# A change to a kernel

A Trainium2 kernel in raw Bass. Each change is traced through the code before it is run; then its result is given, and at the end why.

## The inputs

From the reference program:

~~~python
D_MODEL = 1024
BATCH = 1
SEQ = 512
DEPTH = 1
DA_HEADS = 4
DA_HEAD_DIM = 64
DA_V_DIM = 2 * DA_HEAD_DIM
DA_QK_WIDTH = DA_HEADS * 2 * DA_HEAD_DIM
DA_WIDTH = DA_HEADS * DA_V_DIM
Q_BLOCK = 128
HB_HEADS = 4
HB_HEAD_DIM = 64
HB_WIDTH = HB_HEADS * HB_HEAD_DIM
MAX_NEG_LOGIT = 80.0
GC_HEADS = 4
GC_KEY_DIM = 32
GC_VAL_DIM = 64
GC_KEY_WIDTH = GC_HEADS * GC_KEY_DIM
GC_WIDTH = GC_HEADS * GC_VAL_DIM
GC_GATE_RANK = 16
GC_GATE_NORMALIZER = 16.0
CHUNK = 64
N_BRANCH = 3
D_FF = 4 * D_MODEL
N_MOD = 6
EPS = 1e-6
IN_SIZES = (DA_QK_WIDTH, DA_QK_WIDTH, DA_WIDTH,
            HB_WIDTH, HB_WIDTH, HB_WIDTH, HB_WIDTH, HB_WIDTH,
            GC_KEY_WIDTH, GC_KEY_WIDTH, GC_WIDTH, GC_WIDTH,
            GC_GATE_RANK, GC_GATE_RANK,
            N_BRANCH * D_MODEL)
D_IN = (2 * DA_QK_WIDTH + DA_WIDTH + 5 * HB_WIDTH + 2 * GC_KEY_WIDTH + 2 * GC_WIDTH
        + 2 * GC_GATE_RANK + N_BRANCH * D_MODEL)
DEPTH_2 = 2
N_MIXERS = 2
N_ATTN_LAYERS = (DEPTH_2 + 1) // 2
def setup_inputs(seed=0):
    out = dict(first_inputs(seed))
    for name, value in second_inputs(seed + 1).items():
        if name != "x":
            out[name + "_2"] = value
    return out
def setup_inputs(seed=0):
    import zlib
    import numpy as np
    out = dict(_drawn_inputs(seed))
    spreads = {}
    factors = {'diff_lambda': 2.667,
     'diff_subln_g': 3.711,
     'hgrn_norm_g': 6.04,
     'gla_gate_b': 8.0,
     'gla_norm_g': 7.155,
     'sgu_ln_g_2': 3.682,
     'sgu_ln_b_2': 21.902,
     'ffn_conv_b_2': 3.491,
     'sgu_b_s_2': 4.88}
    for name, (base, spread) in spreads.items():
        noise = np.random.default_rng([zlib.crc32(name.encode()), seed]).standard_normal(out[name].shape)
        drawn = base * np.exp(spread * noise) if base else spread * noise
        out[name] = __import__('jax').numpy.asarray(drawn.astype(out[name].dtype))
    for name, factor in factors.items():
        out[name] = (out[name] * factor).astype(out[name].dtype)
    return out
~~~

## The kernel

This version passes the check below. Parts that the changes do not touch are left out, as marked.

~~~python
import math
import concourse.bass as bass
from concourse import mybir
F32 = mybir.dt.float32
F32R = mybir.dt.float32r
U8 = mybir.dt.uint8
ALU = mybir.AluOpType
ACT = mybir.ActivationFunctionType
AX = mybir.AxisListType.X
ADD, SUB, MUL, MAX, MIN = ALU.add, ALU.subtract, ALU.mult, ALU.max, ALU.min
T = 512
EPS = 1e-6
LAM_INIT = 0.2
KB = 1024
# ... lines 15 to 46 left out
ROUNDS = rounds()
WHOLE = [[s[:3] for s in r if s[3] == (6 if s[0] == "q" else 2)] for r in [[]] + ROUNDS]
# ... lines 49 to 122 left out
VOFF = {}
# ... lines 124 to 131 left out
class Events:
# ... lines 133 to 138 left out
    def up(self, name, *events, by=1):
        n = self.count[name] = self.count.get(name, 0) + by
        if self.counting:
            for event in events:
                assert event not in self.value, event
                self.value[event] = (name, n)
        return self.sem(name), by
    def at(self, event):
        if event is None or self.counting:
            return None, 0
        return self.value[event]
# ... lines 150 to 152 left out
    def wait_ge(self, name, n):
        if name is not None and self.seen.get(name, 0) < n:
            self.e.wait_ge(self.ev.sem(name), n)
            self.seen[name] = n
# ... lines 157 to 165 left out
    at = [(start + gap * i, s, i, step) for s, (steps, (start, gap)) in enumerate(streams) for i, step in enumerate(steps)]
# ... lines 167 to 170 left out
        self.at = {}
# ... lines 172 to 191 left out
        at = self.at
# ... lines 193 to 210 left out
    def place(self):
        at, four, six, seven = self.at, [0, 1, 2, 3], list(range(6)), list(range(7))
        self.take(four, (at["cqk", 0], 0), (at["cqk", 0], 1), (at["lr", 0], 0))
        for d, (tag, n) in enumerate(DENSE):
            if d == 9:
                self.turn = 0
            self.take([0, 3, 6] if d < 9 else [3, 6], (at[tag, n], 0), (at[tag, n], 1))
        self.turn = 0
        self.take(seven, *[(at["up", j], m, g) for j in range(4) for m in range(2) for g in range(3)])
        self.turn = 0
        self.take([3, 4, 5, 6, 0, 1, 2], *[(at["out", j], m) for j in range(2) for m in range(4)])
        self.turn = 0
        self.take(four, *[("tail", "out", k, hf) for hf in range(2) for k in range(8)])
        self.turn = 0
        self.unit, seen = {}, {}
        tags = {"mlp": "w1", "f0": "fi", "f1": "fi", "sgu": "su"}
        for name in ("mlp", "f0", "sgu", "f1"):
            for kind, p, n in STEPS[name]:
                tag = tags[name] if kind == "in" else "dn"
                self.unit[name, kind, p, n] = at[tag, seen.get(tag, 0)]
                seen[tag] = seen.get(tag, 0) + 1
        def stage(name, first, down):
            for kind, p, n in STEPS[name]:
                i = self.unit[name, kind, p, n]
                if kind == "in":
                    self.take(first, (i, 0), (i, 1))
                elif name == "mlp" or p + 1 < len(PIECES[name]):
                    self.take(down, *[(i, m) for m in range(4 if PIECES[name][p] == 4 else 2)])
            if name != "mlp":
                self.turn = 0
                self.take(four, *[("tail", name, k, hf) for hf in range(2) for k in range(8)])
                self.turn = 0
        stage("mlp", six, six)
        self.take(six, *[(at[t, 0], m) for t in ("k", "v") for m in range(2)])
        self.take([5, 6], *[(at["q", j], m) for j in range(4) for m in range(2)])
        self.take([5, 6], *[(at["wo", j], m) for j in range(2) for m in range(4)])
        self.turn = 0
        self.take(four, *[("tail", "attn", k, hf) for hf in range(2) for k in range(8)])
        self.turn = 0
        stage("f0", six, six)
        self.take(six + [7], *[(at["sv", 2 * j + 1], tb) for j in range(6) for tb in range(4)])
        self.turn = 0
        stage("sgu", four, four)
        stage("f1", six, six)
# ... lines 255 to 340 left out
def build(nc, wts, xt, vec, mixc, masks, distw, wst, bsr, out, spill):
    P = Plan()
    U, units, BANK = P.at, P.units, P.bank
    ev = Events(nc)
    up, at = ev.up, ev.at
    base = 16640
    lim = 229344
    def place(name, off, shape, dt=F32):
        n = 4
        for s in shape:
            n *= s
        assert base + off + n <= lim, (name, base + off + n)
        return nc.alloc_sbuf_tensor_at(name, [128] + list(shape), dt, offset=base + off)
# ... lines 354 to 367 left out
    HHI = place("HHI", o, [8, T], F32R); o += 16 * KB
    HLO = place("HLO", o, [8, T], F32R); o += 16 * KB
    RAW = [place(f"RAW{i}", o + 8 * KB * i, [2048]) for i in range(2)]; o += 16 * KB
# ... lines 371 to 373 left out
    SQ = place("SQ", o, [T]); o += 2 * KB
# ... lines 375 to 377 left out
    q0 = o
    PS = nc.alloc_psum_tensor("PS", [128, 8, T], F32)
    first = RAW + [place(f"FW{i}", q0 + 16 * KB + 8 * KB * i, [2048]) for i in range(6)]
    def v(name, j=0, n=1):
        a, w = VOFF[name]
        return V[:, a + j:a + j + n]
    ident, ones, bones = v("ident", 0, 128), v("ones", 0, 128), v("bones", 0, 128)
    H = [(HHI[:, k, :], HLO[:, k, :]) for k in range(8)]
# ... lines 386 to 426 left out
    RF = place("RF", q0 + 90 * KB, [T])
    LX = [place(f"LX{i}", q0 + (76 + 8 * i) * KB, [2048]) for i in range(2)]
    Q2 = place("Q2", q0, [8, T])
    K2 = place("K2", q0 + 16 * KB, [4, T])
    V2 = place("V2", q0 + 24 * KB, [4, 256])
    DW = place("DW", q0 + 28 * KB, [256])
    O2 = place("O2", q0 + 32 * KB, [8, 2, T], F32R)
# ... lines 434 to 439 stand in the diff
    US = [place(f"US{i}", q0 + 48 * KB + 4 * KB * i, [2, T], F32R) for i in range(4)]
    WS = place("WS", q0 + 64 * KB, [8, 128])
    RSB = place("RSB", q0 + 68 * KB, [8, 128])
    BSB = place("BSB", q0 + 72 * KB, [8, 128])
    UE = [place(f"UE{i}", q0 + 12 * KB * (i // 2) + 4 * KB * (i % 2), [2, T], F32R) for i in range(4)]
    QS = [SQ[:, 128 * i:128 * i + 128] for i in range(4)]
    xin = xt.rearrange("p (k t) -> p k t", k=8)
    xout = out.rearrange("p (k t) -> p k t", k=8)
    LEAN = [2.0 ** (2 * h - 1) for h in range(4)]
    spare = [(64, ("sum", "mix")), (16, ("w", U["out", 1])), (0, ("w", U["up", 3])), (32, ("w", U["wo", 1])), (0, ("logits2", 15)),
# ... lines 450 to 469 left out
    def keys(r, d):
# ... lines 471 to 514 left out
    def sync_program(q):
        e = q.e
        def load(i):
            nk, n = P.size(i)
            src = wts[P.off[i]:P.off[i] + 128 * nk * n].rearrange("(p n) -> p n", p=128)
            dst = first[i] if i < 8 else RAW[i % 2]
# ... lines 521 to 523 left out
            e.dma_start(dst[:, 0:nk * n], src).then_inc(*up(name, ("raw", i), by=16))
        for n in range(2):
            e.dma_start(X1[:, 4 * n:4 * n + 4, :], xin[:, 4 * n:4 * n + 4, :]).then_inc(*up(f"x{n}", ("x_in", n), by=16))
        for i in (0, 1, 2, 8, 3, 4, 5, 6, 9, 7):
            load(i)
        e.dma_start(LWT[:, :], mixc[:, NM:NM + LW]).then_inc(*up("lw", ("lw",), by=16))
        load(10)
        q.wait_ge(*at(("sum", "mix")))
        e.dma_start(MC[:, :], mixc[:, 0:NM]).then_inc(*up("mixc", ("mixc",), by=16))
        e.dma_start(MF[:, :], masks).then_inc(*up("masks", ("masks",), by=16))
# ... lines 534 to 541 left out
        def reload(j):
            for s in range(6):
# ... lines 544 to 551 left out
                e.dma_start(GT[j % 3][s][:, :], spill[8 * g + 2 * j + m]).then_inc(*up(f"gate{j % 3}{s}", ("gt", j, s), by=16))
        for step in P.steps:
            if step[0] == "evict" and step[2] == "gate":
# ... lines 555 to 557 left out
                e.dma_start(spill[8 * g + 2 * j + m], T0[2 + m][:, :]).then_inc(*up(f"spill{m}", ("spill", i, m), by=16))
# ... lines 559 to 568 left out
        for j in range(4):
# ... lines 570 to 572 left out
            else:
                a, b = 3 * j - 3, min(3 * j, 8)
                e.dma_start(X[:, a:b, :], xin[:, a:b, :]).then_inc(*up(f"x{j}", *[("x_again", k) for k in range(a, b)], by=16))
        def load_later(a):
            i = U["ada", 8 + a]
            q.wait_ge(*at(("raw_free", U["ada", 6 + a]) if a > 9 else ("merged", 3 + 2 * (a % 2))))
            src = wts[P.off[i]:P.off[i] + 128 * 2048].rearrange("(p n) -> p n", p=128)
            e.dma_start(LX[a % 2][:, :], src).then_inc(*up(f"later{a % 2}", ("raw", i), by=16))
# ... lines 581 to 587 left out
        for hf in range(2):
            for p in ((2, 0, 3, 1), (1, 2, 0, 3))[hf]:
                q.wait_ge(*at(("x_post", "f1", p, hf)))
                e.dma_start(pair_of(xout, p, hf), pair_of(X, p, hf)).then_inc(*up("out", ("out", p, hf), by=16))
        q.wait_ge(*at(("out", 3, 1)))
    def tensor_program(q):
# ... lines 594 to 599 left out
        def mm(o_, l, r, start, stop):
            return e.matmul(o_, l, r, start=start, stop=stop)
        def rows(b, i, c0, ks, xs, xk, start=True, stop=True):
            n = P.size(i)[1]
            for j, k in enumerate(ks):
# ... lines 605 to 611 left out
                last = stop and j == len(ks) - 1
# ... lines 613 to 616 left out
        def rows_nat(b, half, i, tb, ks, hk, start=True, stop=True):
            o_ = PS[:, b, half * 256:half * 256 + 256]
            for j, k in enumerate(ks):
# ... lines 620 to 627 left out
                last = stop and j == len(ks) - 1
# ... lines 629 to 632 left out
        def full(t, i, m, last=1):
            t.then_inc(*up("psum", ("t", i, m), *([("w", i)] if m == last else [])))
            holds(BANK[i, m], ("ev", i, m))
        def tiles(i, xs, xk, last=1):
            for m in range(last + 1):
                full(rows(BANK[i, m], i, 128 * m, range(len(xs)), xs, xk), i, m, last)
        def tiles_wide(i, xs, xk, last=1):
# ... lines 640 to 651 left out
        def sums_half(n, hf):
# ... lines 653 to 656 left out
            mm(PS[:, b, 0:256], ones, SS[:, 256:512], False, True).then_inc(*up("psum", ("sum", n, hf)))
            holds(b, ("post", n, 7, hf))
        def sum_whole(n, b, ss, last):
            free(b)
            q.wait_ge(*at(last))
            mm(PS[:, b, :], ones, ss, True, True).then_inc(*up("psum", ("sum", n)))
            holds(b, ("ln", n))
        def rows_half(b, hf, i, c0, ks, xs, xk, start=True, stop=True, alone=False):
            n = P.size(i)[1]
            ts = slice(256 * hf, 256 * hf + 256)
            for j, k in enumerate(ks):
# ... lines 668 to 675 left out
                last = stop and j == len(ks) - 1
# ... lines 677 to 809 left out
        def low_rank():
            q.wait_ge(*at(("lw",)))
            q.wait_ge(*at(("ev", U["lr", 0], 0)))
            for p in range(2):
                free(7 - p)
                r = slice(32 * p, 32 * p + 32)
                mm(PS[:, 7 - p, :], LWT[r, 128 * p:128 * p + 128], T0[2][r, :], True, True).then_inc(*up("psum", ("zc", p)))
# ... lines 817 to 908 left out
        def mean(kind, n):
# ... lines 910 to 912 left out
            mm(PS[:, cb, :], w_, tm, True, True).then_inc(*up("psum", ("mean", kind, n)))
# ... lines 914 to 948 left out
        for j in range(4):
            i = U["up", j]
            for m in range(2):
                for g, ks in enumerate(cuts):
# ... lines 953 to 965 left out
        def mlp_first(p, n):
            i = P.unit["mlp", "in", p, n]
            if i not in w1:
                tiles(i, H, hk("mlp"))
        stage("mlp", mlp_first, lambda p: [UP[p % 2][:, n] for n in range(8)], "up_lo")
        tiles_wide(U["k", 0], H, hk("attn"))
# ... lines 972 to 975 left out
        for tb in range(4):
            t = mm(PS[:, 7, tb:tb + 1], R[:, 128 * tb:128 * tb + 128], ident[:, 0:1], True, True)
# ... lines 978 to 980 left out
        sum_whole("fin", 7, SS[:, :], ("ss", "fin", 7))
        def logits2(u):
            k, g = u // 2, u // 4
            q.wait_ge(*at(("q2", k)))
            q.wait_ge(*at(("k2", 0)))
            q.wait_ge(*at(("k2", 1)) if g > 1 else (None, 0))
            free(0)
# ... lines 988 to 998 stand in the diff
        def turn2(u):
            S = S2[u % 2]
            q.wait_ge(*at(("weights2", u)))
            free(2)
            free(3)
            for part in range(2):
                for s in range(4):
                    if part or u % 2 or s > 1:
                        t = e.transpose(PS[:, 2 + part, 128 * s:128 * s + 128], S[:, s, 128 * part:128 * part + 128], ident)
# ... lines 1008 to 1010 left out
        def values2(u):
# ... lines 1012 to 1015 left out
            for nn in range(2):
                n = 2 * (u % 2) + nn
                for part, kb in ((0, n - 1), (1, n)):
                    for i in range(2):
                        if kb >= 0:
                            t = mm(PS[64 * i:64 * i + 64, 4, 128 * n:128 * n + 128], V2[:, kb, 64 * g:64 * g + 64],
                                   PT[:, 4 * part + 2 * nn + i, :], part == 0 or n == 0, part == 1)
# ... lines 1023 to 1025 left out
        o2 = [(O2[:, k, 0, :], O2[:, k, 1, :]) for k in range(8)]
        ok = [("o2", k) for k in range(8)]
        def rows2(tag, j, m, k):
            i = U[tag, j]
            xs, xk = (H, hk("attn")) if tag == "q" else (o2, ok)
            end = 6 if tag == "q" else 2
            t = rows(BANK[i, m], i, 128 * m, [k, k + 1], xs[k:k + 2], xk[k:k + 2], k == 0, k == end)
            if k == end:
# ... lines 1034 to 1040 stand in the diff
            if h < 15:
                logits2(h + 1)
            if h > 1:
                values2(h - 2)
            if h:
                turn2(h - 1)
            for s in ROUNDS[h]:
# ... lines 1048 to 1050 left out
        def ffn(before, name):
# ... lines 1052 to 1054 left out
            def first(p, n):
                i = P.unit[name, "in", p, n]
                if i not in ab:
                    tiles(i, H, hk(name))
            stage(name, first, lambda p: [UF[p % 2][:, n] for n in range(PIECES[name][p])], (name, "hid"))
        ffn("attn", "f0")
        def wide(p, tb, r, *hk):
# ... lines 1062 to 1067 left out
            cs = slice(512 * (r % 4), 512 * (r % 4) + 512)
            xh, xl = [x[:, 128 * tb:128 * tb + 128] for x in H[r]]
            mm(PS[:, b, :], xh, WH[u][:, cs], r == 0, False)
            mm(PS[:, b, :], xl, WH[u][:, cs], False, False)
            t = mm(PS[:, b, :], xh, WL[u][:, cs], False, r == 7)
# ... lines 1073 to 1131 left out
    def scalar_program(q):
        e = q.e
        def split(i, p):
            n = P.size(i)[0] * P.size(i)[1]
            cs = slice(n // 4 * p, n // 4 * (p + 1))
            if p == 0:
                q.wait_ge(*at(("raw", i)))
                q.wait_ge(*at(w_free(i)))
            e.activation(WH[i][:, cs], RAW[i % 2][:, cs], ACT.Copy).then_inc(*up("w_hi", ("w_hi", i, p)))
        def split_after(i):
            if P.after(i) is not None:
                for p in range(4):
                    split(P.after(i), p)
        def table():
            e.preload_act_table_set("natural_log_exp_and_others")
        def column(k):
            q.wait_ge(*at(("sc", "mix", k)))
            q.wait_ge(*at(("shift_out", k // 2)))
            e.activation(HHI[:, k, :], T0[k % 4][:, :], ACT.Identity, bias=shift["mix"](k)).then_inc(*up("h_hi", ("h_hi", "mix", k)))
        def row_out(n):
# ... lines 1152 to 1154 left out
            e.activation(ROW[n % 2], PS[:, 3 + n % 2, 0:256], ACT.Copy).then_inc(*up("a_norm", ("row_out", n)))
        def boundary(n):
            _, t1, nx, a, b = ends_of[n]
            def squares(hf, p):
# ... lines 1159 to 1165 left out
                dst = square_of(hf, p).rearrange("p (k t) -> p k t", k=2)
                e.activation(dst, pair_of(X if n == "out" else Y, p, hf), ACT.Square).then_inc(*up("a_norm", ("sqp", n, hf, p)))
            def root(hf):
                r = PS[:, ROOT[hf], 0:256]
                q.wait_ge(*at(("sum", n, hf)))
                e.activation(r, r, ACT.Ln, scale=1.0 / 1024, bias=EPSC[:, 0:1]).then_inc(*up("a_norm", ("ln", n, hf)))
                q.wait_ge(*at(("ln", n, hf)))
                e.activation(r, r, ACT.Exp, scale=-0.5).then_inc(*up("a_norm", ("root", n, hf)))
            def roots(hf):
                r, s = PS[:, ROOT[hf], 0:256], half(T0[3], hf)
                q.wait_ge(*at(("sum", n, hf)))
                e.activation(s, r, ACT.Ln, scale=1.0 / 1024, bias=EPSC[:, 0:1]).then_inc(*up("a_norm", ("ln", n, hf)))
# ... lines 1178 to 1181 left out
            def gained(hf, k):
                y = half(Y[:, k, :], hf)
                q.wait_ge(*at(("sq_last", k) if hf and k > 5 else ("sqp", n, hf, k // 2)))
                e.activation(y, y, ACT.Copy, scale=post[n](k)).then_inc(*up("a_norm", ("gained", hf, k)))
# ... lines 1186 to 1200 left out
            if nx is None:
# ... lines 1202 to 1205 left out
                for p in range(3):
                    q.wait_ge(*at(("y_tail", n, p, 1)))
                    dst = SQ[:, :] if p == 0 else PS[:, last_square[p], :]
                    e.activation(dst.rearrange("p (k t) -> p k t", k=2), pair_of(Y, p, 1), ACT.Square).then_inc(*up("a_norm", ("sqp", n, 1, p)))
# ... lines 1210 to 1245 left out
            if nx != "mlp":
                for k in range(8):
# ... lines 1248 to 1251 left out
                    dst = T0[1 + k % 2][:, :] if k else PS[:, 6, :]
                    e.activation(dst, X[:, k, :], ACT.Square).then_inc(*up("a_norm", ("sq2", nx, k)))
# ... lines 1254 to 1257 left out
            if nx != "mlp":
                q.wait_ge(*at(("sum", nx)))
                e.activation(R[:, :], PS[:, 6, :], ACT.Ln, scale=1.0 / 1024, bias=EPSC[:, 0:1]).then_inc(*up("a_norm", ("ln", nx)))
# ... lines 1261 to 1277 left out
        c0, cn = VOFF["c"]
        e.dma_start(CC[:, :], vec[:, c0:c0 + cn]).then_inc(*up("c", ("c_in",), by=16))
        e.dma_start(V[:, :], vec).then_inc(*up("vec", ("vec",), by=16))
# ... lines 1281 to 1290 left out
        e.activation(MEAN, MEAN, ACT.Ln, scale=1.0 / 1024, bias=EPSC[:, 0:1]).then_inc(*up("a_norm", ("ln", "mix")))
        q.wait_ge(*at(("ln", "mix")))
        e.activation(MEAN, MEAN, ACT.Exp, scale=-0.5).then_inc(*up("a_norm", ("r", "mix")))
# ... lines 1294 to 1312 left out
        for m in range(2):
            q.wait_ge(*at(("t", i, m)))
            e.activation(QKC[:, m, :], PS[:, BANK[i, m], :], ACT.Copy, scale=32.0 ** -0.5 if m == 0 else 1.0).then_inc(*up("a_ev", ("ev", i, m)))
        q.wait_ge(*at(("lb", 0)))
        e.activation(LB[:, 0:4], LB[:, 0:4], ACT.Exp).then_inc(*up("a_mix", ("lb", 1)))
        q.wait_ge(*at(("lam", 0)))
        e.activation(SC[:, 0:2], SC[:, 0:2], ACT.Exp).then_inc(*up("a_mix", ("lam", 1)))
        for p in range(2):
            q.wait_ge(*at(("zc_ev", p)))
            e.activation(G3[0][:, p, :], PC[:, p, :], ACT.Abs).then_inc(*up("a_mix", ("abs_c", p)))
        for p in range(2):
            q.wait_ge(*at(("abs_c", p)))
            e.activation(G3[0][:, p, :], G3[0][:, p, :], ACT.Exp, scale=-1.0).then_inc(*up("a_mix", ("exp_c", p)))
        for p in range(2):
            q.wait_ge(*at(("exp_c", p)))
            e.activation(G3[0][:, p, :], G3[0][:, p, :], ACT.Ln, bias=1.0).then_inc(*up("a_mix", ("ln_c", p)))
        def decay(p, n):
            Z, K_ = ZB[:, 2 * p:2 * p + 2, :], QKB[:, 1 - p, 1:3, :]
            TA, TB, TC = [g_[:, :, :] for g_ in G3]
            if n == 1:
                q.wait_ge(*at(("ev", U["bz", p], 1)))
                q.wait_ge(*at(("la_c", 1) if p == 0 else ("log_b", 0)))
                e.activation(TA, Z, ACT.Abs).then_inc(*up("a_mix", ("abs", p)))
                q.wait_ge(*at(("abs", p)))
                e.activation(TA, TA, ACT.Exp, scale=-1.0).then_inc(*up("a_mix", ("ea", p)))
            elif n == 2:
# ... lines 1339 to 1341 left out
                e.activation(TA, TA, ACT.Ln, bias=1.0).then_inc(*up("a_mix", ("la", p)))
                q.wait_ge(*at(("cap", p)))
                e.activation(TC, TC, ACT.Identity, bias=EPSC[:, 4:5]).then_inc(*up("a_mix", ("excess", p)))
            elif n == 4:
                q.wait_ge(*at(("uc", p)))
                e.activation(TB, TB, ACT.Exp).then_inc(*up("a_mix", ("eu", p)))
                q.wait_ge(*at(("lsc", p)))
                e.activation(TC, TC, ACT.Exp).then_inc(*up("a_mix", ("ec", p)))
                q.wait_ge(*at(("lk", p)))
                e.activation(K_, K_, ACT.Exp, scale=-1.0).then_inc(*up("a_mix", ("sg", p)))
            elif n == 5:
                q.wait_ge(*at(("arg", p)))
                e.activation(TB, TB, ACT.Ln).then_inc(*up("a_mix", ("lg", p)))
        def lag(r):
# ... lines 1356 to 1364 left out
            e.activation(FWD, dec[:, 0, :], ACT.Copy).then_inc(*up("a_mix", ("lag", r)))
        def expo(r, lv):
# ... lines 1367 to 1370 left out
            e.activation(halves(D, lv, 1), halves(D, lv, 1), ACT.Exp, scale=s).then_inc(*up("a_mix", ("expo", r, lv)))
        def ends(r):
# ... lines 1373 to 1376 left out
            e.activation(TD[:, 0:8], SC[:, 8:16], ACT.Exp).then_inc(*up("a_mix", ("td", r)))
# ... lines 1378 to 1383 left out
            e.activation(KH[:, 1, :], BWD[:, 128:512], ACT.Exp, scale=s).then_inc(*up("a_mix", ("ek", r)))
        def ends_q(r):
# ... lines 1386 to 1391 left out
            t.then_inc(*up("a_mix", ("eq", r)))
        def turn(r):
# ... lines 1394 to 1396 left out
            e.activation(KN[:, :, :], PS[:, 4:6, 0:384], ACT.Copy).then_inc(*up("a_mix", ("kn", r)))
        box_order = [("c", 0), ("c", 1), ("b", 0), ("b", 1)]
        def branch_norm(kind, n, step):
            ob, cb, rows, _, _, _, dst, tm, rr = branch(kind, n)
            if step == 0:
# ... lines 1402 to 1407 left out
                e.activation(tm, PS[:, ob, :], ACT.Square).then_inc(*up("a_mix", ("square", kind, n)))
            elif step == 2:
# ... lines 1410 to 1416 left out
                e.activation(rr, PS[:, cb, :], ACT.Ln, scale=1.0 / rows, bias=EPSC[:, 0:1]).then_inc(*up("a_mix", ("ln", kind, n)))
                q.wait_ge(*at(("ln", kind, n)))
                half_ = {} if kind == "a" else {"bias": EPSC[:, 2:3]}
                e.activation(rr, rr, ACT.Exp, scale=-0.5, **half_).then_inc(*up("a_mix", ("r", kind, n)))
            elif step == 3:
                q.wait_ge(*at(("normed" if kind == "a" else "gated", kind, n)))
                q.wait_ge(*at(whole(kind, n)))
                e.activation(dst[0], tm, ACT.Copy).then_inc(*up("h_hi", ("o_hi", kind, n)))
        def attend(h, qb, n):
            if n == 1:
                for i in range(2):
                    q.wait_ge(*at(("logits_ev", h, qb, i)))
                    p = PS[:, 1, :] if i else SB[0][:, :]
                    e.activation(p, p, ACT.Exp, scale=-1.0, bias=SC[:, 22 + i:23 + i],
                                 accum_out=SC[:, 24 + i:25 + i]).then_inc(*up("a_mix", ("p", h, qb, i)))
            elif n == 3:
# ... lines 1433 to 1435 left out
                e.activation(WT[:, :, :], PS[:, 1, :].rearrange("p (k t) -> p k t", k=4), ACT.Copy).then_inc(*up("a_mix", ("wt", h, qb)))
        def prep(h, c):
# ... lines 1438 to 1445 left out
            e.activation(QKH[h % 2][:, c, :], QK[:, h, c, :], ACT.Copy).then_inc(*up("a_mix", ("qk_hi", h, c)))
        def evict(i, tag, n, m):
# ... lines 1448 to 1450 left out
            if tag == "bz":
                e.activation(ZB[:, 2 * n + m, :], ps, ACT.Copy).then_inc(*up("a_ev", ("ev", i, m)))
            elif tag == "bv":
                e.activation(VB[:, 2 * m:2 * m + 2, :], ps.rearrange("p (t n) -> p t n", t=2), ACT.Copy).then_inc(*up("a_ev", ("ev", i, m), ("vb", m)))
            elif tag == "aq":
                q.wait_ge(*at(("log_b", 1)))
                e.activation(QK[:, 2 * n + m, 0, :], ps, ACT.Copy, scale=-LEAN[2 * n + m]).then_inc(*up("a_ev", ("ev", i, m)))
# ... lines 1458 to 1463 left out
            if tag == "av":
                e.activation(VA[:, 2 * m:2 * m + 2, 256 * n:256 * n + 256], ps.rearrange("p (t n) -> p t n", t=2),
                             ACT.Copy).then_inc(*up("a_ev", ("ev", i, m)))
            elif tag == "ak":
                q.wait_ge(*at(("log_b", 1)))
                e.activation(QK[:, 2 * n + m, 1, :], ps, ACT.Copy).then_inc(*up("a_ev", ("ev", i, m)))
            elif tag == "gate":
                q.wait_ge(*at(("spill", U["gate", n - 1], m) if n else ("h", "mix", 6 + m)))
                q.wait_ge(*at(("zc", 1)))
                e.activation(T0[2 + m][:, :], ps, ACT.Copy).then_inc(*up("a_ev", ("ev", i, m)))
# ... lines 1474 to 1501 left out
        def merged_high(k):
# ... lines 1503 to 1505 left out
            e.activation(ME[:, k, 0, :], GT[k // 2 % 3][k % 2][:, :], ACT.Copy).then_inc(*up("h_hi", ("merged_hi", k)))
        sigmoids(0)
        for j in range(4):
            split_after(U["up", j])
# ... lines 1510 to 1513 left out
        for j in range(2):
            split_after(U["out", j])
        boundary("out")
        def mlp_in(p, i2):
            i = U["w1", 4 * p + i2]
            for m in range(2):
# ... lines 1520 to 1526 left out
                e.activation(UP[p % 2][:, n, 0, :], TQ[2 + n % 2][:, :], ACT.Copy).then_inc(*up("h_hi", ("up_hi", p, n)))
        def mlp_out(p, j):
            if p == 3:
                for m in range(2):
# ... lines 1531 to 1535 left out
                    e.activation(HHI[:, k, :], X[:, k, :], ACT.Copy, scale=GF[:, k:k + 1]).then_inc(*up("h_hi", ("h_hi", "attn", k)))
# ... lines 1537 to 1540 left out
                    e.activation(T0[1 if k else 0][:, :], X[:, k, :], ACT.Square, scale=v("gfin", k)).then_inc(*up("a_norm", ("sq", "attn", k)))
        stage("mlp", (U["w1", 0], U["w1", 1]), mlp_in, mlp_out)
        i = U["k", 0]
        split_after(i)
        q.wait_ge(*at(("sum", "attn")))
        e.activation(R[:, :], PS[:, 7, :], ACT.Ln, scale=1.0 / 1024, bias=EPSC[:, 1:2]).then_inc(*up("a_norm", ("ln", "attn")))
        q.wait_ge(*at(("ln", "attn")))
# ... lines 1548 to 1562 stand in the diff
        e.activation(RF[:, :], RF[:, :], ACT.Exp, scale=-0.5).then_inc(*up("a_norm", ("r", "fin")))
        def biased(tag, j, m):
            if tag == "q":
# ... lines 1566 to 1572 stand in the diff
        def expo2(u):
            S = S2[u % 2]
            q.wait_ge(*at(("top2", u)))
            for s in range(4):
                x = S[:, s, 128 if u % 2 == 0 and s < 2 else 0:256]
                e.activation(x, x, ACT.Exp, scale=0.125, bias=C2(u, 4 + s, 1), accum_out=C2(u, 8 + s, 1))
            q.wait_ge(*at(("sink2", u)))
# ... lines 1580 to 1585 stand in the diff
            if u % 2:
                k = u // 2
                q.wait_ge(*at(("o2_ev", k)))
                e.activation(O2[:, k, 0, :], T0[k % 4][:, :], ACT.Copy).then_inc(*up("h_hi", ("o2_hi", k)))
        split_after(U["q", 0])
        biased("q", 0, 0)
        expo2(0)
        biased("q", 0, 1)
        for h in range(17):
            if h:
                turn2(h - 1)
            for tag, j, p in SPLITS[h]:
                split(P.after(U[tag, j]), p)
            for s in WHOLE[h]:
# ... lines 1600 to 1605 left out
        split(U["wo", 3], 0)
        o2_hi(15)
        boundary("attn")
        def ffn(name, L, dead):
            def taken(p, n):
# ... lines 1611 to 1616 left out
                e.activation(UF[p % 2][:, n, 0, :], G, ACT.Copy).then_inc(*up("h_hi", (name, "hid_hi", p, n)))
            stage(name, (U["fi", 22 * L], U["fi", 22 * L + 1]), taken, lambda p, n: None)
# ... lines 1619 to 1621 left out
        e.dma_start(WS[:, :, :], wst.rearrange("p (g t) -> p g t", g=8)).then_inc(*up("ws", ("ws_in",), by=16))
        e.dma_start(BSB[:, :, :], bsr.rearrange("p (g t) -> p g t", g=8)).then_inc(*up("bs", ("bs",), by=16))
# ... lines 1624 to 1630 left out
        for j in range(2, 12):
            split_after(U["sv", j])
# ... lines 1633 to 1636 left out
        for tb in range(4):
            q.wait_ge(*at(("aggr", tb)))
            e.activation(BNA[:, tb, 1:2], BNA[:, tb, 1:2], ACT.Sqrt, bias=EPSC[:, 0:1]).then_inc(*up("a_norm", ("std", tb)))
        def su_out(p, i2):
            for m in range(2):
# ... lines 1642 to 1651 left out
                e.activation((UE if p == 5 else US)[n][:, 0, :], T0[2 * j % 4][:, :], ACT.Copy).then_inc(*up("h_hi", ("us_hi", p, n)))
# ... lines 1653 to 1655 left out
    def vector_program(q):
        e = q.e
        def tt(o_, a, b, f):
            return e.tensor_tensor(o_, a, b, f)
# ... lines 1660 to 1683 left out
        def column(k):
            q.wait_ge(*at(("h_hi", "mix", k)))
            stt(HLO[:, k, :], T0[k % 4][:, :], shift["mix"](k), HHI[:, k, :].bitcast(F32), ADD, SUB).then_inc(*up("h_lo_d", ("h", "mix", k)))
# ... lines 1687 to 1794 left out
        def low(event_hi, event, lo, src, hi):
            q.wait_ge(*at(event_hi))
            tt(lo, src, hi.bitcast(F32), SUB).then_inc(*up("h_lo_d", event))
# ... lines 1798 to 1839 left out
        tt(lb(0), l0, l0, SUB).then_inc(*up("d_mix", ("lb", 0)))
# ... lines 1841 to 1851 left out
        e.tensor_copy(T0[2][0:64, :], PS[0:64, BANK[i, 0], :]).then_inc(*up("d_ev", ("ev", i, 0)))
# ... lines 1853 to 1860 left out
        tt(lb(3), lb(2), lb(2), SUB).then_inc(*up("d_mix", ("lb", 4)))
# ... lines 1862 to 1866 left out
        tt(SC[:, 2:3], SC[:, 0:1], SC[:, 1:2], SUB).then_inc(*up("d_mix", ("lam", 2)))
# ... lines 1868 to 1874 left out
        for p in range(2):
            q.wait_ge(*at(("ln_c", p)))
            stt(PC[:, p, :], PC[:, p, :], 0.0, G3[0][:, p, :], MIN, SUB).then_inc(*up("d_mix", ("la_c", p)))
# ... lines 1878 to 1880 left out
        def decay(p, n):
# ... lines 1882 to 1888 left out
            elif n == 3:
# ... lines 1890 to 1892 left out
                stt(Z, Z, 0.0, TA, MIN, SUB).then_inc(*up("d_mix", ("ls", p)))
            elif n == 4:
                q.wait_ge(*at(("ls", p)))
                q.wait_ge(*at(("excess", p)))
                tt(Z, Z, TC, SUB).then_inc(*up("d_mix", ("lsc", p)))
# ... lines 1898 to 1917 left out
        def differ(r, lv):
# ... lines 1919 to 1924 left out
            tt(halves(D, lv, 0), halves(sums, lv, 0), middle, SUB).then_inc(*up("d_mix", ("differ", r, lv)))
# ... lines 1926 to 1976 left out
        def branch_norm(kind, n, step):
            ob, _, _, _, g, _, dst, tm, rr = branch(kind, n)
# ... lines 1979 to 1983 left out
        def attend(h, qb, n):
# ... lines 1985 to 1995 left out
            elif n == 2:
# ... lines 1997 to 2002 left out
                stt(SB[0][:, :], SB[0][:, :], SC[:, 26:27], PS[:, 1, :], MUL, SUB).then_inc(*up("d_mix", ("weights", h, qb)))
# ... lines 2004 to 2024 left out
                e.tensor_copy(VC[:, 2 * m:2 * m + 2, :], ps.rearrange("p (t n) -> p t n", t=2)).then_inc(*up("d_ev", ("ev", i, m), ("vc", m)))
# ... lines 2026 to 2104 left out
        def mlp_in(p, i2):
            i = U["w1", 4 * p + i2]
            for m in range(2):
# ... lines 2108 to 2114 left out
                low(("up_hi", p, n), ("up_lo", p, n), UP[p % 2][:, n, 1, :], b_, UP[p % 2][:, n, 0, :])
# ... lines 2116 to 2120 left out
        def mlp_out(p, j):
# ... lines 2122 to 2125 left out
            for m in range(2):
# ... lines 2127 to 2130 left out
                if p == 3:
                    q.wait_ge(*at(("h_hi", "attn", k)))
                    stt(HLO[:, k, :], X[:, k, :], GF[:, k:k + 1], HHI[:, k, :].bitcast(F32), MUL, SUB).then_inc(*up("h_lo_d", ("h", "attn", k)))
# ... lines 2134 to 2138 left out
        tt(v("bq", 0, 8), v("bq", 0, 8), v("qf", 0, 8), MUL).then_inc(*up("d_mix", ("bq",)))
# ... lines 2140 to 2145 left out
        for m in range(2):
# ... lines 2147 to 2149 left out
            tt(KS[:, m, :], PS[:, BANK[i, m], :], R[:, :], MUL).then_inc(*up("d_ev", ("ev", i, m)))
        q.wait_ge(*at(("r_col",)))
        e.tensor_copy(RC[:, :], PS[:, 7, 0:4]).then_inc(*up("d_norm", ("rc",)))
# ... lines 2153 to 2159 left out
        q.wait_ge(*at(("r", "fin")))
        def taken2(tag, j, m):
            i = U[tag, j]
            q.wait_ge(*at(("t", i, m)))
            if tag == "q":
                tt(Q2[:, 2 * j + m, :], PS[:, BANK[i, m], :], R[:, :], MUL).then_inc(*up("d_ev", ("ev", i, m)))
            else:
# ... lines 2167 to 2172 stand in the diff
            return SC[:, o_ + a:o_ + a + n]
        def tops2(u):
            S = S2[u % 2]
            sinks = v("sinks", u // 2 * 2, 2).unsqueeze(1).to_broadcast([128, 2, 2])
            q.wait_ge(*at(("logits2", u)))
            q.wait_ge(*at(("dw",)))
            if u > 1:
                q.wait_ge(*at(("turn2", u - 2)))
            for i in range(2):
                for nn in range(2):
                    s, lo = 2 * nn + i, 128 if u % 2 == 0 and nn == 0 else 0
                    t = e.tensor_tensor_reduce(S[:, s, lo:256], PS[:, i, 256 * nn + lo:256 * nn + 256], DW[:, lo:256],
# ... lines 2185 to 2191 left out
            tt(C2(u, 12).rearrange("p (a b) -> p a b", a=2), C2(u, 4).rearrange("p (a b) -> p a b", a=2), sinks, SUB).then_inc(
# ... lines 2193 to 2209 left out
                e.tensor_copy(T0[k % 4][:, :], PS[:, 4, :]).then_inc(*up("d_ev", ("o2_ev", k)))
        taken2("q", 0, 0)
        tops2(0)
        taken2("q", 0, 1)
        for h in range(17):
            for s in WHOLE[h]:
                taken2(*s)
            if h < 16:
                weights2(h)
            if h < 15:
# ... lines 2220 to 2227 stand in the diff
        for s in WHOLE[17]:
            taken2(*s)
        boundary("attn")
        def add_down(name, p, n):
            i = P.unit[name, "dn", p, n]
            w = 4 if PIECES[name][p] == 4 else 2
            for m in range(w):
# ... lines 2235 to 2243 left out
        def ffn(name, L):
            def taken(p, n):
                j = sum(PIECES[name][:p]) + n
                i, G = U["fi", 22 * L + j], TG[j % 4][:, :]
                g, u = T0[j % 2][:, :], T0[2 + j % 2][:, :]
                def cw(r):
                    return v("cw", 66 * L + 22 * r + j)
# ... lines 2251 to 2259 left out
                ts(G, g, cw(2), v("cb", 22 * L + j), MUL, ADD).then_inc(*up("d_mix", ("conv", name, j, 0)))
# ... lines 2261 to 2269 left out
                low((name, "hid_hi", p, n), ((name, "hid"), p, n), UF[p % 2][:, n, 1, :], G, UF[p % 2][:, n, 0, :])
# ... lines 2271 to 2274 left out
        e.tensor_copy(RC[:, :], PS[:, 6, 0:4]).then_inc(*up("d_norm", ("rc2",)))
        def row_sums(h):
            q.wait_ge(*at(("row_sums", h)))
            e.tensor_copy(RSB[:, 4 * h:4 * h + 4, :], PS[:, 6, :].rearrange("p (g t) -> p g t", g=4)).then_inc(*up("d_ev", ("rsb", h)))
# ... lines 2279 to 2292 left out
        for c in range(2):
            for tb in range(4):
                x = VV[:, tb, CUT[c]:CUT[c + 1]]
                q.wait_ge(*at(("rstd", tb)))
                ts(x, x, BNA[:, tb, 0:1], BNA[:, tb, 1:2], SUB, MUL).then_inc(*up("d_norm", ("vn", tb, c)))
# ... lines 2298 to 2303 left out
        def su_out(p, i2):
            for m in range(2):
# ... lines 2306 to 2328 left out
                dst = (UE if p == 5 else US)[n]
# ... lines 2330 to 2333 left out
    def gpsimd_program(q):
        e = q.e
        def tt(o_, a, b, f):
            return e.tensor_tensor(o_, a, b, f)
        def split(i, p):
            n = P.size(i)[0] * P.size(i)[1]
            cs = slice(n // 4 * p, n // 4 * (p + 1))
            q.wait_ge(*at(("w_hi", i, p)))
            if p == 0:
                q.wait_ge(*at(w_free(i)))
            t = tt(WL[i][:, cs], RAW[i % 2][:, cs], WH[i][:, cs].bitcast(F32), SUB)
            t.then_inc(*up("w_lo", ("w_lo", i, p), *([("raw_free", i)] if p == 3 else [])))
        def prep(h, c):
            q.wait_ge(*at(("qk_hi", h, c)))
            tt(QKL[:, h, c, :], QK[:, h, c, :], QKH[h % 2][:, c, :].bitcast(F32), SUB).then_inc(*up("p_mix", ("qk_lo", h, c)))
        def split_after(i):
            if P.after(i) is not None:
                for p in range(4):
                    split(P.after(i), p)
# ... lines 2353 to 2386 left out
        split_after(U["cqk", 0])
        split_after(U["lr", 0])
        def differ(r, lv):
# ... lines 2390 to 2395 left out
            tt(halves(D[:, ::-1, :], lv, 1), halves(sums, lv, 1), middle, SUB).then_inc(*up("p_mix", ("differ_late", r, lv)))
        def reach(r, part):
# ... lines 2398 to 2400 left out
            q.wait_ge(*at(("e" + part, r)))
            for d in range(2):
                c = 128 * (d if part == "k" else 1 - d)
                t = tt(KH[:, d, :], KH[:, d, :], (keys(r, d) if part == "k" else planes[:, 0, :])[:, c:c + 384], MUL)
            t.then_inc(*up("p_mix", ("reach_" + part, r)))
        def branch_norm(kind, n, step):
            _, _, _, _, _, gate, dst, tm, _ = branch(kind, n)
            if step == 2 and gate is not None:
                q.wait_ge(*at(("normed", kind, n)))
                q.wait_ge(*at(("ev", U["cg" if kind == "c" else "bg", 0], n)))
                tt(tm, tm, gate, MUL).then_inc(*up("p_mix", ("gated", kind, n)))
            elif step == 3:
                q.wait_ge(*at(("o_hi", kind, n)))
                tt(dst[1], tm, dst[0].bitcast(F32), SUB).then_inc(*up("h_lo_p", ("o", kind, n)))
        for step, *a in P.steps:
            if step == "split":
                split(*a)
# ... lines 2418 to 2425 left out
        for j in range(4):
            split_after(U["up", j])
        for j in range(2):
            split_after(U["out", j])
# ... lines 2430 to 2433 left out
                    q.wait_ge(*at(("sq", "fin", k)))
                    q.wait_ge(*at(("ss", "fin", k - 1) if k > 1 else ("sq", "fin", 0)))
                    tt(SS[:, :], SS[:, :], SQ[:, :], ADD).then_inc(*up("p_norm", ("ss", "fin", k)))
        for kind, p, n in STEPS["mlp"]:
            i = P.unit["mlp", kind, p, n]
            if i not in (U["w1", 0], U["w1", 1]):
                split_after(i)
# ... lines 2441 to 2456 stand in the diff
        split(U["wo", 3], 0)
        o2_low(15)
        boundary("attn")
        stage("f0", (U["fi", 0], U["fi", 1]), lambda p, n: None)
        boundary("f0")
        split_after(U["sv", 2])
        q.wait_ge(*at(("ws_in",)))
        for g in range(8):
            e.affine_select(out=WS[:, g, :], in_=WS[:, g, :], compare_op=ALU.is_ge, fill=0.0, base=0, pattern=[[1, 128]],
                            channel_multiplier=-1).then_inc(*up("p_mix", ("ws", g)))
        for j in range(3, 12):
            split_after(U["sv", j])
# ... lines 2469 to 2492 left out
def kernel(**inputs):
# ... lines 2494 to 2497 left out
    I = {k: np.asarray(a) for k, a in inputs.items()}
    def W(name):
        if "." in name:
            n, i = name.split(".")
# ... lines 2502 to 2561 left out
~~~

## The check

Each version is built for the chip and then run in the instruction-level simulator with its race detector on. The run must end, and the outputs must be finite and agree with the reference within bounds. A version can fail by a data race, a semaphore race, a deadlock, NaN or inf, wrong values, a read of memory that it has not written, or a refusal by the build. The simulator fills memory that was never written with NaN and refuses most reads of bytes that still belong to an earlier tile. The race detector takes semaphore waits and drains, with what follows from them, as order. Queue order serves between TensorE's matmuls and transposes, except in the row-tile case below; on another engine it does not order a compute instruction's write after an earlier compute instruction's read, whatever the distance. It also counts as data races, when nothing orders them, two engines on one PSUM bank and 32-partition quadrant, reads included; two matmuls from different row tiles of one tiling mode into one bank and quadrant; and two Pool instructions in which different Q7 cores both read or both write the same 16 partitions, the cores being counted from each operand's start partition. A wait on an engine's compute instruction covers its earlier compute instructions. Most reads of SBUF or PSUM bytes last written under another tensor's name are refused, padding included.

## Change 1, to the kernel above

~~~diff
--- before.py
+++ after.py
@@ -434,6 +434,8 @@
     S2 = [place(f"S2{i}", q0 + 64 * KB + 4 * KB * i, [4, 256]) for i in range(2)]
     PT = place("PT", q0 + 72 * KB, [8, 128])
     KS = place("KS", q0 + 76 * KB, [2, T])
+    KSH, KSL = [place(f"KS{n}", q0 + a * KB, [2, T], F32R) for n, a in (("H", 72), ("L", 76))]
+    K2H, K2L = [place(f"K2{n}", q0 + a * KB, [4, T], F32R) for n, a in (("H", 82), ("L", 16))]
     UF = [place(f"UF{i}", q0 + 32 * KB * i, [8, 2, T], F32R) for i in range(2)]
     TG = [place(f"TG{i}", q0 + 64 * KB + 2 * KB * i, [T]) for i in range(4)]
     VV = place("VV", q0, [4, 3072])
@@ -988,11 +990,11 @@
             free(1)
             for nn in range(2):
                 n = 2 * (u % 2) + nn
-                low = max(n - 1, 0)
-                w = 128 * (n + 1 - low)
-                for i in range(2):
-                    r, c0 = slice(64 * i, 64 * i + 64), 256 * nn + 256 - w
-                    t = mm(PS[:, i, c0:c0 + w], Q2[r, k, 128 * n:128 * n + 128], K2[r, g, 128 * low:128 * low + w], True, True)
+                low, c0 = (n - 1, 256 * nn) if n else (0, 128)
+                for f, (part, keys) in enumerate(((0, K2H), (1, K2H), (0, K2L))):
+                    for i in range(2):
+                        r = slice(64 * i, 64 * i + 64)
+                        t = mm(PS[:, i, c0:c0 + 256], O2[r, k, part, 128 * n:128 * n + 128], keys[r, g, 128 * low:128 * low + 256], f == 0, f == 2)
             t.then_inc(*up("psum", ("logits2", u)))
             for i in range(2):
                 holds(i, ("logits2_ev", u, i))
@@ -1034,7 +1036,7 @@
                 full(t, i, m, 1 if tag == "q" else 3)
         for m in range(2):
             for k in (0, 2, 4, 6):
-                if (m, k) == (1, 4):
+                if (m, k) == (1, 6):
                     logits2(0)
                 rows2("q", 0, m, k)
         for h in range(17):
@@ -1548,15 +1550,24 @@
         e.activation(R[:, :], R[:, :], ACT.Exp, scale=-0.5).then_inc(*up("a_norm", ("r", "attn")))
         q.wait_ge(*at(("w", U["dn", 15])))
         e.dma_start(DW[:, :], distw).then_inc(*up("dw", ("dw",), by=16))
+        def doubled(m, dst, src, last):
+            for n in range(4):
+                h2, d = n // 2, n % 2
+                t = e.dma_start(dst[64 * d:64 * d + 64, 2 * m + h2, :].bitcast(F32), src[64 * h2:64 * h2 + 64, m, :].bitcast(F32))
+                t.then_inc(*up(f"dupk{m}", *([("k2", m)] if last and n == 3 else []), by=16))
         for m in range(2):
             q.wait_ge(*at(("ev", i, m)))
             e.activation(KS[:, m, :], KS[:, m, :], ACT.Identity, bias=v("bk", m)).then_inc(*up("a_mix", ("ks", m)))
             q.wait_ge(*at(("ks", m)))
-            for n in range(4):
-                h2, d = n // 2, n % 2
-                t = e.dma_start(K2[64 * d:64 * d + 64, 2 * m + h2, :], KS[64 * h2:64 * h2 + 64, m, :])
-                t.then_inc(*up(f"dupk{m}", *([("k2", m)] if n == 3 else []), by=16))
-        split_after(U["v", 0])
+            e.activation(KSH[:, m, :], KS[:, m, :], ACT.Copy).then_inc(*up("a_mix", ("ks_hi", m)))
+            split(U["q", 0], m)
+        for m in range(2):
+            q.wait_ge(*at(("ks_hi", m)))
+            doubled(m, K2H, KSH, False)
+        for m in range(2):
+            split(U["q", 0], 2 + m)
+            q.wait_ge(*at(("ks_lo", m)))
+            doubled(m, K2L, KSL, True)
         q.wait_ge(*at(("sum", "fin")))
         e.activation(RF[:, :], PS[:, 7, :], ACT.Ln, scale=1.0 / 1024, bias=EPSC[:, 0:1]).then_inc(*up("a_norm", ("ln", "fin")))
         q.wait_ge(*at(("ln", "fin")))
@@ -1566,7 +1577,9 @@
                 k = 2 * j + m
                 q.wait_ge(*at(("ev", U["q", j], m)))
                 q.wait_ge(*at(("bq",)))
-                e.activation(Q2[:, k, :], Q2[:, k, :], ACT.Identity, scale=v("qf", k), bias=v("bq", k)).then_inc(*up("a_mix", ("q2", k)))
+                e.activation(Q2[:, k, :], Q2[:, k, :], ACT.Identity, scale=v("qf", k), bias=v("bq", k)).then_inc(*up("a_mix", ("q2_full", k)))
+                q.wait_ge(*at(("q2_full", k)))
+                e.activation(O2[:, k, 0, :], Q2[:, k, :], ACT.Copy).then_inc(*up("a_mix", ("q2_hi", k)))
         def C2(u, a, n=4):
             o_ = 24 + 20 * (u % 2)
             return SC[:, o_ + a:o_ + a + n]
@@ -1580,6 +1593,9 @@
             e.activation(C2(u, 12), C2(u, 12), ACT.Exp).then_inc(*up("a_mix", ("p2", u)))
         def turn2(u):
             q.wait_ge(*at(("turn2", u)))
+            if u == 0:
+                q.wait_ge(*at(("k2", 0)))
+                q.wait_ge(*at(("k2", 1)))
             c = 2 if u % 2 == 0 else 0
             e.activation(PT[:, c:8, :], PS[:, 2:4, :].rearrange("p b (c t) -> p (b c) t", c=4)[:, c:8, :], ACT.Copy).then_inc(*up("a_mix", ("pt", u)))
         def o2_hi(u):
@@ -2167,6 +2183,10 @@
                 k = 4 * j + m
                 q.wait_ge(*at(("k2", 0)))
                 q.wait_ge(*at(("k2", 1)))
+                if k > 2:
+                    q.wait_ge(*at(("logits2", min(4 * k - 9, 15))))
+                if k == 7:
+                    q.wait_ge(*at(("x_fin", 7)))
                 ts(Y[:, k, :], PS[:, BANK[i, m], :], v("bo", k), None, ADD).then_inc(*up("d_ev", ("ev", i, m)))
         def C2(u, a, n=4):
             o_ = 24 + 20 * (u % 2)
@@ -2220,8 +2240,8 @@
                 tops2(h + 1)
             if h > 1:
                 o2_low(h - 2)
-            if 3 <= h < 11:
-                k = h - 3
+            if h > 8:
+                k = h - 9
                 q.wait_ge(*at(("r", "fin")))
                 stt(X[:, k, :], X[:, k, :], v("gfin", k), RF[:, :], MUL, MUL).then_inc(*up("d_norm", ("x_fin", k)))
         o2_low(15)
@@ -2441,16 +2461,29 @@
             if (kind, p) == ("dn", 3):
                 mlp_squares(n)
         split_after(U["k", 0])
-        split_after(U["v", 0])
+        for m in range(2):
+            split(U["q", 0], m)
+            q.wait_ge(*at(("ks_hi", m)))
+            tt(KSL[:, m, :], KS[:, m, :], KSH[:, m, :].bitcast(F32), SUB).then_inc(*up("p_mix", ("ks_lo", m)))
+        for p in range(2, 4):
+            split(U["q", 0], p)
+        def q2_low(k):
+            q.wait_ge(*at(("q2_hi", k)))
+            tt(O2[:, k, 1, :], Q2[:, k, :], O2[:, k, 0, :].bitcast(F32), SUB).then_inc(*up("p_mix", ("q2", k)))
         def o2_low(u):
             if u % 2:
                 k = u // 2
                 q.wait_ge(*at(("o2_hi", k)))
                 tt(O2[:, k, 1, :], T0[k % 4][:, :], O2[:, k, 0, :].bitcast(F32), SUB).then_inc(*up("h_lo_p", ("o2", k)))
         split_after(U["q", 0])
+        q2_low(0)
+        q2_low(1)
         for h in range(17):
             for tag, j, p in SPLITS[h]:
                 split(P.after(U[tag, j]), p)
+            for tag, j, m in WHOLE[h]:
+                if tag == "q":
+                    q2_low(2 * j + m)
             if h > 2:
                 o2_low(h - 3)
         o2_low(14)
~~~

### Trace

1. Hunks in diff order.
 - Layout: KSH at q0+72K (4K), KSL at q0+76K (4K), K2H at q0+82K (8K), K2L at q0+16K (8K).
 - `logits2`: three F32R matmuls per row half, 256 columns, banks 0 and 1, operands `O2` and `K2H`/`K2L`.
 - First `logits2(0)` moves from (1,4) to (1,6).
 - Scalar: `ks_hi`, `doubled` (sixteen DMAs, `dupk0`/`dupk1`), pieces of unit q0 in place of `split_after(U["v", 0])`.
 - `biased`: `q2_full`, `q2_hi` into `O2[:, k, 0]`.
 - `turn2(0)` waits for both `k2`.
 - Vector `taken2`: waits before `Y`; `x_fin` moves to h = 9..16.
 - Gpsimd: `ks_lo`, `q2_low`.

2. Space. Each new tile ends at or below q0+90K, and `RF` already ends at q0+92K, so nothing grows. KSH shares PT (72..76K), KSL shares KS (76..80K), K2L shares the now unused K2, and K2H ends where `RF` begins.

3. KS/KSL in place. Scalar writes `KS[:, m, :]`, waits `("ks", m)`, writes `KSH`, raises `ks_hi`. Gpsimd waits `("ks_hi", m)` and then subtracts into KSL over the same bytes. KS is read before it is replaced, and nothing printed reads KS afterwards. The DMAs read the bytes as KSL, the name they were last written under. Planes m=0 and m=1 are disjoint, so the vector eviction of m=1 cannot meet KSL m=0.

4. DMA dtype and count. The Trainium skill says a float32r destination always casts and that casting needs the GpSimd queue. Here both sides are `.bitcast(F32)`, so the scalar queue only copies. For m=0: four DMAs to K2H and four to K2L, 8×16 = 128 on `dupk0`; `("k2", 0)` is recorded only with `last and n == 3`, so its waiters ask for 128. No intermediate value is waited on, and 128 is reached only when all eight have landed. Partitions: n=1 gives h2=0, d=1, so KS rows 0..63 go to rows 64..127 of plane 2m, the same mapping as the removed loop.

5. Do scalar and gpsimd lock each other? Scalar: ks_hi 0, split(q0,0), ks_hi 1, split(q0,1), K2H DMAs, split(q0,2), wait ks_lo 0, K2L DMAs, split(q0,3), wait ks_lo 1. Gpsimd: split(q0,0), ks_lo 0, split(q0,1), ks_lo 1, then pieces 2 and 3. ks_lo 0 needs `w_hi` piece 0 and ks_hi 0, both already issued; ks_lo 1 likewise. There is no cycle. Whether `P.after(U["v", 0])` is q0 stands in omitted lines; both engines use the same replacement.

6. KSH against PT. The first PT write is `turn2(0)` on scalar, which now waits `("k2", 0)` and `("k2", 1)`; the counts of 128 include the KSH reads. For u=0 it writes chunks 2..7 only. `values2(0)` skips n=0 part 0 through `kb >= 0`, so stale KSH bytes in chunks 0,1 are not read; u=1 writes all eight.

7. Matmul columns. u=0, nn=0: n=0, low=0, c0=128, columns 128..383. nn=1: n=1, low=0, c0=256, columns 256..511. Does the second group destroy the first? It overwrites 256..383, which held unwanted scores, with `start` at f=0. The skill says `first_mm` clears bits over the bank, not data, so 128..255 survive, and that group is already finished. `tops2` reads from lo=128 for nn=0. u=1: n=2, low=1, keys 128..383; n=3, low=2, keys 256..511, inside T=512. Products are hi·hi, lo·hi, hi·lo, with stop at f=2.

8. Row tiles. i=0 uses rows 0..63 into bank 0, i=1 uses rows 64..127 into bank 1. Interleaving by i never puts two row tiles into one bank, and `free(0)`, `free(1)` cover earlier tenants. Moving the first call to (1,6) only places it between accumulating matmuls of a bank among 5 and 6.

9. Q halves in O2. `q2_hi(k)` waits `q2_full`, then writes part 0. Gpsimd waits `q2_hi`, writes part 1, raises `("q2", k)`; `logits2` waits that, which orders both halves. Reuse: `o2_hi` waits `("o2_ev", k)`, which stands after `values2(2k+1)`, and on TensorE that follows `logits2(2k+1)`. `o2_low` waits `o2_hi`. So every read of the query planes precedes the overwrite. O2 is also written earlier than before; earlier tenants at q0+32K are unprinted, but `q2_hi` stands behind eviction of a q tile, itself behind all MLP matmuls.

10. Does the longer q2 chain lock? Scalar: split_after(q0), biased(0,0), expo2(0), biased(0,1). Gpsimd: split_after(q0), q2_low(0), q2_low(1). q2_low(0) needs only q2_hi(0); it lets PE run `logits2(0)`, then tops2(0), expo2(0), biased(0,1), q2_low(1). `logits2(2)` at h=1 needs q2(1), available. In the loop `q2_low` follows the same `WHOLE[h]` as `biased`; gpsimd's prior waits there are SPLITS pieces, which scalar issues first, and `o2_low(h-4)`, an older turn. No cycle in printed lines.

11. K2H against Y. New waits are logits2(3), (7), (11), (15) for k=3..6. This matches Y at q0+76K: Y[3] lies on K2H plane 0, whose last reader is u=3; Y[4] on plane 1, u=7; Y[5], u=11; Y[6], u=15. Y[7] lies on RF, last read by x_fin 7, and k==7 waits for it. Y's address is unprinted, but every number fits. Y[0..2] over KS/KSL still waits both `k2`.

12. Own-event wait: x_fin 7 is issued on vector at h=16, after `WHOLE[16]`. If tile wo(1,3) stood in WHOLE[16] or earlier, vector would block itself. ROUNDS is left out; wo(1,3) is the last of the planned tiles, and a `WHOLE[17]` loop follows h=16, where x_fin 7 has been issued. Likewise k=6 needs logits2(15), issued by PE at h=14, so it must stand in WHOLE[14] or later, which the last tiles suggest.

13. x_fin count: h=9..16 gives k=0..7, eight updates. That k=7 wait also covers earlier X writes before `boundary("attn")`. Q2's region frees at `("logits2", 15)`, after gpsimd's Q2 reads through `("q2", 7)`.

14. Weighing: no printed line yields a fault. The riskiest new access is Y over K2H and RF, closed by `q.wait_ge(*at(("logits2", min(4 * k - 9, 15))))` and the `x_fin` wait; the residual risk is a self-block if the hidden ROUNDS places wo(1,3) early, or a hidden tenant of the moved tiles. The forecast is a pass.

Verdict before the run: it passes the check (chance of passing: 77 in 100).

### Result

The version passed the check. It also gave the right result on a Trainium2 chip.

## Why change 1 passed

A near version failed with a data race:

~~~text
RaceCondition: Single-core race (core 0)
WRITE(Y_143) without proper synchronization with prior op READ(RF_144) which is DVE instruction #908, but this WRITE is only synchronized with DVE instructions through #905.
Prior Instruction I-17628 : DVE TensorScalarPtr out=[dt.float32@X2_136_set+3584:[[4096, 128], [1, 512]]] in=[dt.float32@X2_136_set+3584:[[4096, 128], [1, 512]], dt.float32@V_49_set+463:[[1059, 128], [1, 1]], dt.float32@RF_144_set:[[512, 128], [1, 512]]] op0=AluOpType.mult reverse0=False op1=AluOpType.mult reverse1=False apply_transpose=False is_tensor_scalar_addr=False is_scalar_tensor_tensor=True is_tensor_tensor_scan=False negate_second_output=False  update:S[d_norm]++1
[cut]
~~~

From that version to this one:

~~~diff
--- before.py
+++ after.py
@@ -2186,4 +2186,6 @@
                 if k > 2:
                     q.wait_ge(*at(("logits2", min(4 * k - 9, 15))))
+                if k == 7:
+                    q.wait_ge(*at(("x_fin", 7)))
                 ts(Y[:, k, :], PS[:, BANK[i, m], :], v("bo", k), None, ADD).then_inc(*up("d_ev", ("ev", i, m)))
         def C2(u, a, n=4):
~~~

The closest place is `Y[:, 7, :]`, the last output tile of the attention projection. With `Y` at q0+76K, an offset inferred from the waits and confirmed for this slot by the message, it starts at q0+90K, exactly the 2 KiB of `RF`. This change also moves the final `x_fin` reads of `RF` from h = 3..10 to h = 9..16, so the read for k = 7 comes at h = 16, close before that write.

Both instructions run on the vector engine. The stated check decides the case: outside TensorE, queue order does not order a compute instruction's write after an earlier compute instruction's read, whatever the distance. For k = 7 the `logits2` wait is `min(19, 15)`, event 15, raised by TensorE, and it says nothing about the `x_fin` read. `q.wait_ge(*at(("x_fin", 7)))` supplies the missing order, and by the check it also covers the seven earlier `x_fin` reads.

The near version lacks only those two lines. Its message names `WRITE(Y_143)` against `READ(RF_144)`, instruction #908, with synchronization only through #905. The prior instruction writes at X offset 3584 = 7×512, so it is `x_fin` 7. In the kernel before the change that read was issued at h = 10; which wait covered it is not printed. Whether the near version's race would harm a chip is not run.

The trace in hindsight. The forecast was right. Step 11 decided it: it puts `Y[7]` on `RF` and closes it with the `x_fin` wait, and the near version's message confirms that overlap.

One statement in step 11 is false: "Y[0..2] over KS/KSL". KS and KSL occupy q0+76K to 80K, which holds only Y[0] and Y[1]; Y[2] is at 80K to 82K.

Steps 9, 11, 12 and 14 left doubts on unprinted tenants of O2's bytes, the address of `Y` and the place of the last tile in `ROUNDS`. The pass settles that no self-block and no reported race occurs there in this build. Step 5's relation between v0 and q0 also rested on an omitted line. Step 9 is too broad where it calls the earlier tenants at q0+32K unprinted: `FW2` to `FW5`, in the printed line that defines `first`, occupy q0+32K to 64K.

To carry over. When a change moves an instruction that reads a buffer later, find which tensor next reuses those bytes and check for a wait that covers that read (on it or on a later compute instruction of its engine) or an explicit drain, even when the reader and the overwriting instruction share the vector queue.
